# A change to a kernel

A Trainium2 kernel in raw Bass. Each change is traced through the code before it is run; then its result is given, and at the end why.

## The inputs

From the reference program:

~~~python
D_MODEL = 1024
BATCH = 1
SEQ = 256
DEPTH = 2
N_EVEN = (DEPTH + 1) // 2
N_ODD = DEPTH // 2
DN_ALPHA = (2.0 * DEPTH) ** 0.25
DN_BETA = (8.0 * DEPTH) ** -0.25
LN_EPS = 1e-5
NEG = -1e30
Q_BLOCK = 128
GM_WIDTH = D_MODEL // 2
GM_GROUPS = 4
GM_GROUP_DIM = GM_WIDTH // GM_GROUPS
GM_CHUNK = 128
MLA_HEADS = 8
MLA_NOPE = 64
MLA_ROPE = 32
MLA_V = 64
MLA_Q_RANK = D_MODEL // 4
MLA_KV_RANK = D_MODEL // 8
ROPE_BASE = 10000.0
AB_IN = 2 * GM_WIDTH + MLA_Q_RANK + MLA_KV_RANK + MLA_ROPE
AB_MIX = GM_WIDTH + MLA_HEADS * MLA_V
AB_SPLITS = (GM_WIDTH, 2 * GM_WIDTH, 2 * GM_WIDTH + MLA_Q_RANK,
             2 * GM_WIDTH + MLA_Q_RANK + MLA_KV_RANK)
NSA_HEADS = 16
NSA_GROUPS = 2
NSA_HPG = NSA_HEADS // NSA_GROUPS
NSA_DH = 64
NSA_CMP_LEN = 32
NSA_CMP_STRIDE = 16
NSA_CMP_HIDDEN = 256
NSA_SEL_LEN = 64
NSA_TOPK = 8
NSA_SEL_QBLOCK = 64
NSA_WINDOW = 512
NSA_BRANCHES = 3
NSA_KV = NSA_GROUPS * NSA_DH
C_MIX = NSA_HEADS * NSA_DH
NSA_FORCE = 1e4
MOE_GROUPS = 4
def setup_inputs(seed=0):
    out = dict(first_inputs(seed))
    for name, value in second_inputs(seed + 1).items():
        if name != "x":
            out[name + "_2"] = value
    return out
def setup_inputs(seed=0):
    import zlib
    import numpy as np
    out = dict(_drawn_inputs(seed))
    spreads = {}
    factors = {'ab_gm_ln_b': 7.038,
     'ab_mla_q_norm': 5.566,
     'ab_mla_kv_norm': 3.625,
     'c_cmp_pos': 3.972,
     'c_gate_b': 5.108,
     'moe_b_rg': 5.027,
     'moe_b_re': 5.488,
     'norm_mix_2': 7.652,
     'norm_ffn_2': 3.483,
     'attn_q_norm_2': 8.0,
     'attn_k_norm_2': 8.0,
     'moe_b_rg_2': 7.678,
     'moe_b_re_2': 6.547,
     'final_norm_2': 2.834}
    for name, (base, spread) in spreads.items():
        noise = np.random.default_rng([zlib.crc32(name.encode()), seed]).standard_normal(out[name].shape)
        drawn = base * np.exp(spread * noise) if base else spread * noise
        out[name] = __import__('jax').numpy.asarray(drawn.astype(out[name].dtype))
    for name, factor in factors.items():
        out[name] = (out[name] * factor).astype(out[name].dtype)
    return out
~~~

## The kernel

This version passes the check below. Parts that the changes do not touch are left out, as marked.

~~~python
from contextlib import ExitStack
import numpy as np
import concourse.bass as bass
from concourse import mybir
F32 = mybir.dt.float32
I32 = mybir.dt.int32
ALU = mybir.AluOpType
ACT = mybir.ActivationFunctionType
AX = mybir.AxisListType
P = 128
D = 1024
TOK = 256
TT = TOK // P
KC = D // P
NEG = -1e30
RING = 6
# ... lines 17 to 30 left out
LN_EPS, RMS_EPS = 1e-5, 1e-6
CONSTS = 9
class Phase:
    def __init__(self, kind, layer, fn=0):
        self.kind, self.layer, self.fn = kind, layer, fn
        self.slot0 = 0
        self.moe = 0
        self.xt = 0
        self.h = 0
        self.ln = 0
# ... lines 41 to 47 left out
def build_model(nc, a, out, plan):
    with ExitStack() as ctx:
        def sb(name, shape, dt=F32):
            return ctx.enter_context(nc.sbuf_tensor(name, shape, dt))
        def sem(name):
            return ctx.enter_context(nc.semaphore(name))
# ... lines 54 to 57 left out
        gain = sb("gain", [P, D])
        shift = sb("shift", [P, D])
        mod = sb("mod", [P, 6 * D])
        mod_rows = sb("mod_rows", [P, 512])
        select = sb("select", [P, 16])
# ... lines 63 to 68 left out
        before = sb("before", [P, P])
# ... lines 70 to 77 left out
        acc = ctx.enter_context(nc.psum_tensor("acc", [P, TT, D], F32))
        pa = ctx.enter_context(nc.psum_tensor("pa", [P, 2, 512], F32))
        pb = ctx.enter_context(nc.psum_tensor("pb", [P, 2, 512], F32))
# ... lines 81 to 84 left out
        freed = sem("slot_freed")
        h_ready = sem("h_ready")
        xt_ps = sem("xt_ps")
        xt_ready = sem("xt_ready")
# ... lines 89 to 94 left out
        ln_used = sem("ln_used")
# ... lines 96 to 98 left out
        small = sem("small_loaded")
        out_done = sem("out_done")
        phase_done = sem("phase_done")
# ... lines 102 to 106 left out
        class Link:
            def __init__(self, eng, s):
                self.eng, self.s, self.n = eng, s, 0
            def __call__(self, ins):
                self.n += 1
                ins.then_inc(self.s, 1)
                self.eng.wait_ge(self.s, self.n)
        def slot_wait(eng, q):
            eng.wait_ge(full[q % RING], FILL * (q // RING + 1))
        def slot_fill(sp, q, parts):
            if q >= RING:
                sp.wait_ge(freed, q - RING + 1)
            for dst, src in parts:
                sp.dma_start(dst, src).then_inc(full[q % RING], 16)
        def bc(v, shape):
            return v.to_broadcast(shape)
# ... lines 123 to 140 left out
        def input_wait(eng, ph, t=TT - 1):
            if ph.h == 0:
                eng.wait_ge(x_loaded, 16)
                eng.wait_ge(consts, CONSTS)
            else:
                eng.wait_ge(h_ready, TT * (ph.h - 1) + t + 1)
        def transpose_tensor(pe, src, ph=None):
            for t in range(TT):
                if ph:
                    input_wait(pe, ph, t)
                dst = by_chunk((pa, pb)[t])
# ... lines 152 to 154 left out
        def transpose_scalar(act, n, dst):
            act.wait_ge(xt_ps, 2 * n + 1)
            nc.scalar.copy(dst[:, :, 0:P], by_chunk(pa)).then_inc(xt_ready, 1)
        def transpose_vector(dve, n, dst):
            dve.wait_ge(xt_ps, 2 * n + 2)
            nc.vector.tensor_copy(dst[:, :, P:TOK], by_chunk(pb)).then_inc(xt_ready, 1)
        def gain_pool(pool, n, g, b=None):
            if n:
                pool.wait_ge(ln_used, n)
            if b is None:
                pool.dma_start(gain[:, :], g.partition_broadcast(P)).then_inc(ln_loaded, 32)
                return
            pool.dma_start(gain[:, :], g.partition_broadcast(P)).then_inc(ln_loaded, 16)
            pool.dma_start(shift[:, :], b.partition_broadcast(P)).then_inc(ln_loaded, 16)
# ... lines 169 to 175 left out
        def pow_pool(pool, cols, eps=None):
            n = served.next()
            pool.wait_ge(var_ready, n)
            x = stat[:, cols]
            if eps is not None:
                nc.gpsimd.tensor_scalar(x, x, eps, None, ALU.add).then_inc(eps_added, 1)
                pool.wait_ge(eps_added, n)
            else:
                pool.sem_inc(eps_added, 1)
            nc.gpsimd.tensor_tensor(x, x, half[:, 0:cols.stop - cols.start], ALU.pow).then_inc(rstd_ready, 1)
        def tile_pows(pool, eps):
            for t in range(TT):
                pow_pool(pool, slice(32 + t, 33 + t), eps)
        def rstd_wait(dve, ahead=0):
            for _ in range(ahead + 1):
                n = awaited.next()
            dve.wait_ge(rstd_ready, n)
        def ln_vector(dve, ph, link, mixed=False):
            dve.wait_ge(ln_loaded, 32 * (ph.ln + 1))
            v = nc.vector
            for t in range(TT):
# ... lines 197 to 200 left out
                link(v.scalar_tensor_tensor(x, x, ALPHA, acc[:, t, :], ALU.mult, ALU.add))
# ... lines 202 to 205 left out
                v.tensor_scalar(stat[:, 32 + t:33 + t], mv[:, 1:2], LN_EPS, None, ALU.add).then_inc(var_ready, 1)
                link(v.scalar_tensor_tensor(x, x, mv[:, 0:1], gain[:, :], ALU.subtract, ALU.mult))
                rstd_wait(dve)
                v.scalar_tensor_tensor(x, x, stat[:, 32 + t:33 + t], shift[:, :], ALU.mult, ALU.add).then_inc(h_ready, 1)
                dve.wait_ge(h_ready, TT * ph.lnh + t + 1)
            dve.sem_inc(ln_used, 1)
        junk = work[:, 9200:9200 + D]
        def mod_of(i):
            return mod[:, i * D:(i + 1) * D]
        def square_scalar(act, x, col, to=junk):
            nc.scalar.activation(to, x, ACT.Square, scale=float(D) ** -0.5, accum_out=stat[:, col:col + 1]).then_inc(squared, 1)
            act.wait_ge(squared, squares.next())
            act.sem_inc(var_ready, 1)
        def squares_scalar(act, first, to=junk):
            for t in range(TT):
                act.wait_ge(x_ready, first + t + 1)
                square_scalar(act, X[:, t, :], 32 + t, to)
        def scale_vector(dve, ln, link, which):
            dve.wait_ge(ln_loaded, 32 * (ln + 1))
            link(nc.vector.scalar_tensor_tensor(shift[:, :], mod_of(which + 1), 1.0, gain[:, :], ALU.add, ALU.mult))
        def modulate_vector(dve, link, which, t, h):
            v = nc.vector
            link(v.tensor_tensor(HM[:, t, :], X[:, t, :], shift[:, :], ALU.mult))
            rstd_wait(dve)
            v.scalar_tensor_tensor(HM[:, t, :], HM[:, t, :], stat[:, 32 + t:33 + t], mod_of(which), ALU.mult, ALU.add).then_inc(h_ready, 1)
            dve.wait_ge(h_ready, h)
        def gated_vector(dve, link, which, t, n):
            link(nc.vector.tensor_tensor(HM[:, t, :], acc[:, t, :], mod_of(which)[:, :], ALU.mult))
            nc.vector.tensor_tensor(X[:, t, :], X[:, t, :], HM[:, t, :], ALU.add).then_inc(x_ready, 1)
# ... lines 235 to 240 stand in the diff
                gated_vector(dve, link, 2, t, ph.x0 + t + 1)
                modulate_vector(dve, link, 3, t, TT * (nxt.h - 1) + t + 1)
            dve.sem_inc(ln_used, 1)
        area = Area(work)
        m_xg = XT[:, :, 0:P]
        m_p = area.take(TT, P)
        m_pw = area.take(TT, P)
# ... lines 248 to 268 left out
        def moe_names(ph):
            if ph.fn == FN1:
                return a["moe_w_gate"][ph.layer], a["moe_w_up"][ph.layer], a["moe_w_down"][ph.layer]
            return a["moe_w1_2"][ph.layer], a["moe_w3_2"][ph.layer], a["moe_w2_2"][ph.layer]
        def router_pool(pool, ph):
# ... lines 274 to 276 left out
            for lo, hi, n in ((0, NG, "g"), (NG, NG + NE, "e")):
                pool.dma_start(wr[:, :, lo:hi], a[f"moe_w_r{n}{s}"][ph.layer].rearrange("(k p) n -> p k n", p=P)).then_inc(wr_loaded, 16)
                pool.dma_start(br[:, lo:hi], a[f"moe_b_r{n}{s}"][ph.layer].partition_broadcast(P)).then_inc(wr_loaded, 16)
        def router_tensor(pe, ph):
            pe.wait_ge(xt_ready, 2 * (ph.xt + 1))
# ... lines 282 to 303 left out
        def router_vector(dve, ph, link):
            v = nc.vector
            def first_of(out_, x, m, iv, tmp, n):
                link(v.tensor_tensor(tmp, x, bc(m.unsqueeze(2), [P, TT, n]), ALU.is_equal))
                link(v.scalar_tensor_tensor(tmp, tmp, -64.0, bc(iv.unsqueeze(1), [P, TT, n]), ALU.mult, ALU.add))
                link(v.tensor_reduce(m_s[:, 15, :], tmp, AX.X, ALU.min))
                link(v.tensor_tensor(out_, tmp, bc(m_s[:, 15, :].unsqueeze(2), [P, TT, n]), ALU.is_equal))
            dve.wait_ge(logits_done, ph.moe + 1)
            link(v.tensor_tensor(m_log, pa[:, :, 0:NG + NE], bc(br[:, :].unsqueeze(1), [P, TT, NG + NE]), ALU.add))
# ... lines 313 to 318 left out
            v.tensor_tensor(m_g[1], lg, bc(gmax.unsqueeze(2), [P, TT, NG]), ALU.subtract).then_inc(rexp_in, 1)
# ... lines 320 to 329 left out
            v.tensor_tensor(m_a, o1, o2, ALU.add).then_inc(assign_ready, 1)
# ... lines 331 to 348 left out
            dve.sem_inc(extra_ready, 1)
        def round_sync(sp, ph, g, wait_free, fills, slot_of, inc):
# ... lines 351 to 355 left out
            for i in range(n):
                dst = slot_of(i)
                wait_free(i)
                if i < n - n_down:
                    for m, w in enumerate((gate, up)):
                        src = w[ex].rearrange("j (c p r) f -> c p j (r f)", p=P, r=rows)[i]
                        sp.dma_start(dst[:, m * SLOT // 2:(m + 1) * SLOT // 2].rearrange("p (j f) -> p j f", j=SIDE), src).then_inc(fills(i), inc)
                else:
                    for m in range(2):
                        c = i - (n - n_down)
                        src = down[bass.ds(g * SIDE + m * 2, 2), c * P:(c + 1) * P, :].rearrange("j p f -> p j f")
                        sp.dma_start(dst[:, m * SLOT // 2:(m + 1) * SLOT // 2].rearrange("p (j f) -> p j f", j=2), src).then_inc(fills(i), inc)
# ... lines 368 to 420 left out
        def round_scalar(act, ph, r, t, freed_up, freed_all):
            fn = ph.fn
            act.wait_ge(r["gathered"], t + 1 + START)
            nc.scalar.copy(m_xg[:, 0:4, :], pa[:, 0, :].rearrange("p (k c) -> p k c", c=P)).then_inc(r["xg_copied"], 1)
# ... lines 425 to 427 left out
            nc.scalar.copy(m_yg[:, 0:4, :], pa[:, 0, :].rearrange("p (k c) -> p k c", c=P)).then_inc(r["y_copied"], 1)
        def round_vector(dve, ph, r, t, g, freed_all):
# ... lines 430 to 437 left out
            v.tensor_tensor(one, bc(iota[:, :].unsqueeze(1).unsqueeze(1), shape),
                            bc(m_rank[:, :, ex].unsqueeze(3), shape), ALU.is_equal).then_inc(r["p_ready"], 1)
            dve.wait_ge(r["p_ready"], t + 1 + START)
            dve.wait_ge(r["pwt_ps"], t + START)
            v.tensor_tensor(gated, one, bc(m_w[:, :, ex].unsqueeze(3), shape), ALU.mult).then_inc(r["pw_ready"], 1)
# ... lines 443 to 453 left out
        def moe_sync(sp, ph):
            n = moe_slots(ph.fn)
            with sp.Fori(0, ROUNDS) as g:
                def wait_free(i):
                    sp.wait_ge(freed, ph.slot0 + g * n + i - RING + 1)
                round_sync(sp, ph, g, wait_free, lambda i: full[(ph.slot0 + i) % RING],
# ... lines 460 to 472 left out
        def moe_tensor(pe, ph):
            n = moe_slots(ph.fn)
            router_tensor(pe, ph)
            with pe.Fori(0, ROUNDS) as g:
                def wait_full(i):
                    q = ph.slot0 + i
                    pe.wait_ge(full[q % RING], g * (FILL * (n // RING)) + FILL * (q // RING + 1))
                round_tensor(pe, ph, R[0], g + ROUNDS * ph.moe, wait_full, (freed, 1),
                             lambda i: ring[:, (ph.slot0 + i) % RING, :])
# ... lines 482 to 493 left out
        def moe_other(eng, ph, body, last=False):
            n = moe_slots(ph.fn)
            up = n - ph.fn // P
            with eng.Fori(0, ROUNDS) as g:
                body(R[0], g + ROUNDS * ph.moe, g,
                     lambda e: e.wait_ge(freed, ph.slot0 + g * n + up),
                     lambda e: e.wait_ge(freed, ph.slot0 + g * n + n))
            if last:
                eng.wait_ge(R[0]["added"], ROUNDS * (ph.moe + 1) + START)
            eng.wait_ge(extra_ready, ph.moe + 1)
            more = eng.value_load(extra_i[0:1, ph.moe, 0:1], min_val=0, max_val=MAXPASS - 1)
            base = eng.value_load(extra_i[0:1, ph.moe, 1:2], min_val=0, max_val=4 * (MAXPASS - 1))
            unit = UNITS // n
            with eng.If(more > 0):
                eng.wait_ge(R[0]["added"], ROUNDS * (ph.moe + 1) + START)
                eng.wait_ge(R[0]["rank_next"], ROUNDS * (ph.moe + 1) + START)
                with eng.Fori(0, more) as ps:
                    with eng.Fori(0, ROUNDS) as g:
# ... lines 512 to 515 left out
            if last:
                eng.wait_ge(R[1]["added"], (base + more) * ROUNDS + START)
        def tables_pool(pool, link):
# ... lines 519 to 522 left out
            g.memset(mod_rows[:, :], 0.0).then_inc(consts, 1)
# ... lines 524 to 535 left out
            link(g.tensor_scalar(thresh[:, :], thresh[:, :], 1.0, float(CAP), ALU.add, ALU.mult))
            g.memset(extra_f[:, :], 0.0).then_inc(consts, 1)
        MODC = 6 * D // 512
        CTXC = 2 * D // 512
        area = Area(work)
        area.at = 8208
        d_cond = area.take(KC, CAP)
        d_raw = area.take(2 * KC)
        d_sel = work[:, 6144:6144 + (MODC + CTXC) * P].rearrange("p (n c) -> p n c", c=P)
        c_mod = work[:, 9200:9200 + 2 * D]
# ... lines 546 to 551 stand in the diff
            done = 0
            for l in range(layer + 1):
                for m in range(n % 2, MODC if l < layer else n + 1, 2):
                    done += 32 if l == 0 and m < CTXC else 16
            return done
        def d_part(n, early):
            return work[:, 5120 + n % 2 * 512:5632 + n % 2 * 512] if n >= early else XT[:, 2 * (n % 2):2 * (n % 2) + 2, :].rearrange("p k c -> p (k c)")
        def w_mod_sync(sp, ph, layer):
            w = a["w_mod_2"][layer]
            for n in range(MODC):
                q = ph.slot_mod + n
                dst = ring[:, q % RING, :].rearrange("p (k c) -> p k c", k=KC)
                src = w[:, n * 512:(n + 1) * 512].rearrange("(k p) c -> p k c", p=P)
                slot_fill(sp, q, [(dst[:, 0:4, :], src[:, 0:4, :]), (dst[:, 4:8, :], src[:, 4:8, :])])
        def cond_pool(pool, layer):
            pool.dma_start(d_raw, a["cond"]).then_inc(small, 16)
        def cond_vector(dve, layer):
            nc.vector.memset(d_cond, 0.0).then_inc(cond_ready, 1)
        def cond_scalar(act, ph, layer):
            act.wait_ge(small, ph.small)
            act.wait_ge(cond_ready, layer + 1)
            nc.scalar.activation(d_cond[:, :, 0:2], d_raw.rearrange("p (c k) -> p k c", c=2), ACT.Silu).then_inc(cond_silu, 1)
        def block_tensor(pe, ph, layer, n):
            if n == 0:
                pe.wait_ge(cond_silu, layer + 1)
            else:
                pe.wait_ge(part_copied, MODC * layer + n)
# ... lines 579 to 585 left out
            last.then_inc(freed, 1)
        def block_scalar(act, ph, layer, n, early):
            act.wait_ge(freed, ph.slot_mod + n + 1)
            if n >= 2:
                act.wait_ge(rows_moved[n % 2], rows_count(layer, n - 2))
            nc.scalar.copy(d_part(n, early), d_bank).then_inc(part_copied, 1)
        def rows_pool(pool, layer, early):
            if layer:
                pool.wait_ge(row_ps, MODC + CTXC)
            pool.dma_start(mod_rows[64:64 + MODC, :], a["b_mod_2"][layer].rearrange("(n c) -> n c", c=512)).then_inc(bias_loaded, 16)
            for n in range(MODC):
                pool.wait_ge(part_copied, MODC * layer + n + 1)
                part = d_part(n, early)
# ... lines 599 to 634 stand in the diff
            for i in range(n):
                dst = ring[:, (q0 + i) % RING, 0:kk * width].rearrange("p (k c) -> p k c", k=kk)
                src = weights_of(w, slice(0, width), kk, i)
                h = kk // 2
                slot_fill(sp, q0 + i, [(dst[:, 0:h, :], src[:, 0:h, :]), (dst[:, h:kk, :], src[:, h:kk, :])])
        area = Area(work)
        area.at = 6144
# ... lines 642 to 649 left out
        CAUSAL = dict(e=t_e, rows=[(0, 0, P), (512, 2, TOK)], blocks=[(0, 0), (P, 512), (2 * P, P), (3 * P, 512 + TOK), (512, 512 + P), (512 + P, 512 + TOK + P)])
        WHOLE = dict(e=HM, rows=[(0, 0, 512)], blocks=[(b * P, b * P) for b in range(8)])
        def pair_rows(v, lo, w):
            return v[:, lo:lo + 2 * w].rearrange("p (u w) -> p u w", u=2)
        def att_tensor(pe, ph, sp):
            n0, n = ph.att0, ph.natt
            for i in range(n + 3):
                if i < n:
                    if i >= 2:
                        pe.wait_ge(s_exp, n0 + i - 1)
                    for dst, lhs, rhs in sp["scores"](i, s_banks(i)):
                        last = nc.tensor.matmul(dst, lhs, rhs, start=True, stop=True)
                    last.then_inc(s_done, 1)
                j = i - 2
                if 0 <= j < n:
# ... lines 665 to 667 left out
                    for dst, src in sp["blocks"]:
                        last = nc.tensor.transpose(acc[:, 1, dst:dst + P], sp["e"][:, j % 2, src:src + P], ident[:, :])
                    last.then_inc(s_pt, 1)
                j = i - 3
                if j >= 0:
# ... lines 673 to 676 left out
                    for dst, lhs, rhs, first, end in sp["values"](j, sp["pt"][:, j % 2, :]):
                        last = nc.tensor.matmul(dst, lhs, rhs, start=first, stop=end, skip_group_check=True)
# ... lines 679 to 681 left out
        def att_scalar(act, ph, sp):
            n0, n = ph.att0, ph.natt
            w = len(sp["blocks"]) * P
            for i in range(n + 3):
                if i < n:
# ... lines 687 to 690 left out
                    for lo, k, width in sp["rows"]:
                        for u in range(2):
                            c = slice(lo + u * width, lo + (u + 1) * width)
# ... lines 694 to 697 left out
                if 0 <= j < n:
# ... lines 699 to 701 left out
                    nc.scalar.copy(sp["pt"][:, j % 2, 0:w], acc[:, 1, 0:w]).then_inc(s_ptc, 1)
                j = i - 3
                if j >= 0 and j % sp["per_pair"] == sp["per_pair"] - 1:
                    act.wait_ge(s_pv, n0 + j + 1)
                    nc.scalar.copy(sp["out"][:, j // sp["per_pair"], :], acc[:, 0, 0:TOK]).then_inc(s_out, 1)
                if sp["extra"]:
                    sp["extra"](act, i)
        def att_vector(dve, ph, sp):
            n0, n = ph.att0, ph.natt
            v = nc.vector
            for i in range(n + 1):
                if i < n:
# ... lines 714 to 723 left out
                    for lo, k, width in sp["rows"]:
                        last = v.tensor_reduce(t_m[:, i % 2, k:k + 2], pair_rows(flat, lo, width), AX.X, ALU.max, negate=True)
                    last.then_inc(s_max, 1)
                j = i - 1
                if j >= 0:
# ... lines 729 to 736 left out
                    for lo, k, width in sp["rows"]:
                        x = pair_rows(sp["e"][:, j % 2, :], lo, width)
                        last = v.tensor_tensor(x, x, bc(t_s[:, j % 2, k:k + 2].unsqueeze(2), [P, 2, width]), ALU.mult)
                    last.then_inc(s_norm, 1)
        def out_tensor(pe, ph, q0):
            pe.wait_ge(s_out, ph.out0 + ph.nout)
            for t in range(TT):
                for c in range(KC):
# ... lines 745 to 750 left out
                    if c == 3 and t == 1:
                        last.then_inc(freed, 1)
                if t == 0:
                    last.then_inc(mix_done, 1)
            last.then_inc(freed, 1)
            pe.wait_ge(freed, q0 + 2)
            pe.sem_inc(mix_done, 1)
# ... lines 758 to 760 left out
        g_cx = area.take(TT, D)
# ... lines 762 to 765 left out
        g_tmp = area.take(D)
# ... lines 767 to 772 left out
        cx_ready, kt_cleared, q_copied = sem("context_ready"), sem("keys_cleared"), sem("q_copied")
        qk_ready, qkt_ps, qkt_copied = sem("qk_ready"), sem("qkt_ps"), sem("qkt_copied")
        G_EARLY = 8
        def gqa_spec(extra=None):
            def scores(i, banks):
                pair, t = i // TT, i % TT
                for u, keys in enumerate((g_kte, g_kto)):
# ... lines 780 to 784 left out
                    for u in range(2):
                        yield (acc[u * HD:(u + 1) * HD, 0, t * P:(t + 1) * P], g_v[:, b, j * HD:(j + 1) * HD],
                               weights[:, (4 * u + b) * P:(4 * u + b + 1) * P], b == 0, b == 3)
            return dict(WHOLE, scores=scores, values=values, masked=False, gate=None, per_pair=TT, extra=extra, out=XT,
                        pt=work[:, 0:2048].rearrange("p (a c) -> p a c", a=2))
        def gqa_sync(sp, ph):
            stream_sync(sp, a["attn_w_qkv_2"][0], ph.slot0, 4, 2, D + 2 * NKV * HD)
# ... lines 792 to 808 stand in the diff
            pool.wait_ge(kt_cleared, 2)
            pow_pool(pool, slice(0, 48))
            rows_pool(pool, 1, G_EARLY)
        def gqa_tensor(pe, ph):
            transpose_tensor(pe, HM, ph)
            pe.wait_ge(cx_ready, 1)
            pe.wait_ge(xt_ready, 2 * (ph.xt + 1))
            transpose_tensor(pe, g_cx)
            pe.wait_ge(xt_ready, 2 * (ph.xt + 2))
            for k in range(KC):
                q = ph.slot0 + k // 2
# ... lines 820 to 822 left out
                for t in range(TT):
                    fl = dict(start=(k == 0), stop=(k == KC - 1))
# ... lines 825 to 827 left out
                    nc.tensor.matmul(pa[:, t, :], lat, w[:, D:D + 512], **fl)
                    last = nc.tensor.matmul(pb[:, t, :], g_hct[:, k, t * P:(t + 1) * P], w[:, D:D + 512], **fl)
                if k % 2:
                    last.then_inc(freed, 1)
# ... lines 832 to 834 left out
            pe.wait_ge(part_copied, MODC + G_EARLY)
# ... lines 836 to 840 left out
            for j in range(NKV):
                for t in range(4):
                    last = nc.tensor.transpose((pa, pb)[j // 2][:, j % 2, t * P:(t + 1) * P],
                                               work[:, (t * NKV + j) * P:(t * NKV + j + 1) * P], ident[:, :])
            last.then_inc(qkt_ps, 1)
            pe.wait_ge(qkt_copied, 2)
            pe.wait_ge(kt_cleared, 2)
# ... lines 848 to 856 stand in the diff
            act.wait_ge(freed, ph.slot0 + 4)
            for t in range(TT):
                last = nc.scalar.copy(HM[:, t, :], acc[:, t, :])
            last.then_inc(q_copied, 1)
            for n in range(G_EARLY):
                block_scalar(act, ph, 1, n, G_EARLY)
            for n in (G_EARLY - 2, G_EARLY - 1):
                act.wait_ge(rows_moved[n % 2], rows_count(1, n))
            act.wait_ge(qkt_ps, 1)
            nc.scalar.mul(g_q[:, 0:4, :], acc[:, 0, :].rearrange("p (k c) -> p k c", c=TOK), HD ** -0.5)
            nc.scalar.copy(g_kte[0:HD, 0:2, :], pa[0:HD, :, :])
            nc.scalar.copy(g_kto[HD:P, 0:2, :], pa[HD:P, :, :]).then_inc(qkt_copied, 1)
            att_scalar(act, ph, gqa_spec(lambda e, i: G_EARLY <= i + G_EARLY - 3 < MODC and block_scalar(e, ph, 1, i + G_EARLY - 3, G_EARLY)))
        def gqa_vector(dve, ph, link):
# ... lines 871 to 882 stand in the diff
            dve.sem_inc(cx_ready, 1)
            transpose_vector(dve, ph.xt, XT)
            transpose_vector(dve, ph.xt + 1, g_hct)
            dve.wait_ge(freed, ph.slot0 + 4)
            for i, bank in enumerate((pa, pb)):
                link(v.tensor_copy(g_v[:, 2 * i:2 * i + 2, :], bank[:, :, 256:512]))
# ... lines 889 to 892 left out
            sq = g_tmp.rearrange("p (h e) -> p h e", e=HD)
            for i, x in enumerate(rows):
                link(v.tensor_tensor(sq, x, x, ALU.mult))
                link(v.tensor_reduce(stat[:, 16 * i:16 * i + 16], sq, AX.X, ALU.add))
            link(v.tensor_scalar(stat[:, 0:48], stat[:, 0:48], 1.0 / HD, RMS_EPS, ALU.mult, ALU.add))
            dve.sem_inc(var_ready, 1)
            rstd_wait(dve)
            for i, x in enumerate(rows):
                link(v.tensor_tensor(x, x, bc(stat[:, 16 * i:16 * i + 16].unsqueeze(2), [P, 16, HD]), ALU.mult))
                link(v.tensor_tensor(x, x, bc(g_gain[:, i // 2, :].unsqueeze(1), [P, 16, HD]), ALU.mult))
            for t in range(TT):
                for x in (rows[t], keys[:, t * NKV:(t + 1) * NKV, :]):
# ... lines 905 to 907 left out
                    cos, sin = (bc(g_rope[:, t, s, :, :].unsqueeze(1), [P, n, 2, 16]) for s in range(2))
                    u1, u2 = (g_tmp[:, o:o + 32 * n].rearrange("p (h a e) -> p h a e", h=n, a=2) for o in (0, 512))
# ... lines 910 to 914 left out
                    link(v.tensor_tensor(x2, x2, u1, ALU.add))
            link(v.tensor_copy(work[:, 0:2048].rearrange("p (n u e) -> p n u e", u=2, e=HD)[:, :, 1, :], keys))
            dve.sem_inc(qk_ready, 1)
# ... lines 918 to 923 left out
        GD = D // 4
        area = Area(work)
        f_tab_flat = area.take(2, 4 * TOK)
        f_tab = f_tab_flat.rearrange("p t (s n) -> p t s n", s=4)
        f_a = area.take(KC, 2 * TOK)
        f_ps, f_copied, f_done = sem("dft_ps"), sem("dft_copied"), sem("dft_done")
# ... lines 930 to 936 stand in the diff
        def fourier_tensor(pe, ph):
            input_wait(pe, ph)
            pe.wait_ge(small, ph.small)
            for c in range(KC):
                if c >= 4:
                    pe.wait_ge(f_copied, c - 3)
# ... lines 943 to 951 left out
                        last = nc.tensor.matmul(acc[:, c // 4, (c % 4) * TOK:(c % 4 + 1) * TOK], f_tab[:, i, 2 + s, (c % 2) * P:(c % 2 + 1) * P],
                                                f_a[:, 2 * g + i, s * TOK:(s + 1) * TOK], start=(i + s == 0), stop=(i + s == 2))
            last.then_inc(f_done, 1)
            out_tensor(pe, ph, ph.slot0)
        def fourier_scalar(act, ph):
            act.wait_ge(f_done, 1)
# ... lines 958 to 963 stand in the diff
            dve.sem_inc(ln_used, 1)
            for c in range(KC):
                dve.wait_ge(f_ps, c + 1)
                v.tensor_copy(f_a[:, c, :], (pa, pb)[c // 2 % 2][:, c % 2, :]).then_inc(f_copied, 1)
            dve.wait_ge(f_done, 1)
            v.tensor_copy(XT[:, 4:8, :], acc[:, 1, :].rearrange("p (k c) -> p k c", c=TOK)).then_inc(s_out, 1)
# ... lines 970 to 972 left out
        GW = D // 2
        NGM = GW // P
        QR, KVR = D // 4, D // 8
        LAT = QR + KVR + ROPE
        AB_IN = 2 * GW + LAT
        wide = Area(mod)
# ... lines 979 to 1021 left out
        def ab_spec():
# ... lines 1023 to 1033 left out
            return dict(CAUSAL, scores=scores, values=values, masked=True, gate=None, per_pair=1, extra=None, out=XT[:, NGM:KC, :],
# ... lines 1035 to 1038 left out
        def ab_pool(pool, ph):
# ... lines 1040 to 1048 left out
        def ab_tensor(pe, ph):
            transpose_tensor(pe, X, ph)
            pe.wait_ge(xt_ready, 2 * (ph.xt + 1))
            for k in range(KC):
# ... lines 1053 to 1064 left out
                if k % 2:
                    last.then_inc(freed, 1)
# ... lines 1067 to 1107 left out
        def ab_scalar(act, ph):
            for dst, src in (
# ... lines 1110 to 1115 left out
                act.dma_start(dst, src).then_inc(b_small, 16)
            act.dma_start(gain[:, 0:GW], a["ab_gm_ln_g"][0].partition_broadcast(P)).then_inc(b_small, 16)
            act.dma_start(gain[:, GW:D], a["ab_gm_ln_b"][0].partition_broadcast(P)).then_inc(b_small, 16)
# ... lines 1119 to 1122 left out
            act.wait_ge(freed, ph.slot0 + 4)
# ... lines 1124 to 1127 left out
            nc.scalar.copy(b_latt, pb[:, :, :].rearrange("p a (m c) -> p (a m) c", m=2)[:, 0:3, :]).then_inc(latt_copied, 1)
# ... lines 1129 to 1132 left out
            nc.scalar.copy(b_vals, pa[:, :, :]).then_inc(up_copied, 1)
# ... lines 1134 to 1138 left out
        def ab_vector(dve, ph, link):
# ... lines 1140 to 1154 left out
            dve.sem_inc(ang_ready, 1)
# ... lines 1156 to 1158 left out
            dve.sem_inc(ws_ready, 1)
            dve.wait_ge(freed, ph.slot0 + 4)
# ... lines 1161 to 1178 left out
            v.tensor_scalar(stat[:, 0:6], stat[:, 0:6], LN_EPS, None, ALU.add).then_inc(var_ready, 1)
            rstd_wait(dve)
# ... lines 1181 to 1184 left out
            dve.sem_inc(lat_ready, 1)
# ... lines 1186 to 1190 left out
            dve.sem_inc(vn_ready, 1)
# ... lines 1192 to 1207 left out
            dve.sem_inc(gm_read, 1)
            link(v.tensor_tensor(y, y, b_u, ALU.mult))
            dve.sem_inc(s_out, 1)
# ... lines 1211 to 1219 left out
            dve.sem_inc(b_qk, 1)
# ... lines 1221 to 1226 left out
        SH, SG, SD = 16, 2, 64
# ... lines 1228 to 1263 left out
        def nsa_spec(extra=None):
# ... lines 1265 to 1269 left out
            def values(i, weights):
                pair, br = i // 2, i % 2
                g = 2 * pair // (SH // SG)
                dst = [acc[u * SD:(u + 1) * SD, 0, 0:TOK] for u in range(2)]
# ... lines 1274 to 1290 left out
        def nsa_pool(pool, ph):
            pool.wait_ge(phase_done, ph.i)
            for dst, src in ((n_w2[:, 0, :, :], a["c_w_ck2"][0].rearrange("(c p) n -> p c n", p=P)),
                             (n_w2[:, 1, :, :], a["c_w_cv2"][0].rearrange("(c p) n -> p c n", p=P)),
                             (n_pos, a["cmp_pos_cols"]), (n_gb, a["c_gate_b"][0].partition_broadcast(P))):
                pool.dma_start(dst, src).then_inc(small, 16)
# ... lines 1297 to 1309 left out
        def nsa_tensor(pe, ph):
            transpose_tensor(pe, X, ph)
            pe.wait_ge(xt_ready, 2 * (ph.xt + 1))
            def w_of(k):
                return ring[:, (ph.slot0 + k // 2) % RING, 0:2 * C_IN].rearrange("p (k c) -> p k c", k=2)[:, k % 2, :]
            for k in range(KC):
                if k % 2 == 0:
                    slot_wait(pe, ph.slot0 + k // 2)
# ... lines 1318 to 1336 left out
            for k in range(KC):
# ... lines 1338 to 1340 left out
                if k % 2:
                    last.then_inc(freed, 1)
            pe.wait_ge(n_ftr, 1)
            for i in range(2):
                slot_wait(pe, ph.slot0 + 4 + i)
# ... lines 1346 to 1348 left out
                last.then_inc(freed, 1)
# ... lines 1350 to 1356 left out
            pe.wait_ge(small, ph.small)
# ... lines 1358 to 1388 left out
        def nsa_scalar(act, ph):
# ... lines 1390 to 1397 left out
            act.wait_ge(freed, ph.slot0 + 6)
# ... lines 1399 to 1406 left out
            for t in range(TT):
                act.wait_ge(n_tps, t + 1)
                nc.scalar.copy(n_pct[0:NB, 0:8, t * P:(t + 1) * P], acc[0:NB, 0, :].rearrange("p (h c) -> p h c", c=P)).then_inc(n_tcp, 1)
            att_scalar(act, ph, nsa_spec(lambda e, i: N_EARLY <= i + N_EARLY - 3 < MODC and block_scalar(e, ph, 0, i + N_EARLY - 3, N_EARLY)))
        def nsa_vector(dve, ph, link):
# ... lines 1412 to 1415 left out
            for u in range(2):
                r = slice(u * SD, (u + 1) * SD)
                last = v.tensor_copy(n_kt[r, u, :, :, :], pa[r, :, :].rearrange("p i (g c) -> p i g c", g=SG))
            last.then_inc(n_second, 1)
            dve.wait_ge(small, ph.small)
            for i in range(2):
                for g in range(SG):
                    seen = pb[:, i, g * TOK:(g + 1) * TOK]
                    src = bass.AP(seen.tensor, seen.offset, [list(seen.ap[0]), [2, CC], [CS, NB]])
                    last = v.tensor_tensor(n_ft[:, i, :, g * NB:(g + 1) * NB], src, bc(n_pos[:, i * CC:(i + 1) * CC].unsqueeze(2), [P, CC, NB]), ALU.add)
            last.then_inc(n_ftr, 1)
            dve.wait_ge(freed, ph.slot0 + 4)
# ... lines 1428 to 1431 left out
            v.tensor_tensor(n_gate, n_v[:, :, 3 * P:VW], bc(n_gb.unsqueeze(1), [P, TT, 3 * SH]), ALU.add).then_inc(n_gin, 1)
# ... lines 1433 to 1440 left out
            for t in range(TT):
                for u in range(2):
                    half_n = SH // 2 * NB
                    last = v.scalar_tensor_tensor(n_e[:, t, u::2, :], pa[:, u, t * half_n:(t + 1) * half_n].rearrange("p (h n) -> p h n", n=NB),
                                                  1.0, bc(n_shut[:, t, :].unsqueeze(1), [P, SH // 2, NB]), ALU.mult, ALU.add)
            link(last)
            link(v.tensor_reduce(n_max, n_e, AX.X, ALU.max))
            v.tensor_tensor(n_e, n_e, bc(n_max.unsqueeze(3), [P, TT, SH, NB]), ALU.subtract).then_inc(n_xin, 1)
            dve.wait_ge(n_xout, 1)
            link(v.tensor_reduce(n_sum, n_e, AX.X, ALU.add))
# ... lines 1451 to 1453 left out
            link(v.tensor_tensor(n_e, n_e, bc(n_sum.unsqueeze(3), [P, TT, SH, NB]), ALU.mult))
            link(v.tensor_tensor(n_e, n_e, bc(n_open.unsqueeze(2), [P, TT, SH, NB]), ALU.mult))
            dve.sem_inc(n_pr, 1)
# ... lines 1457 to 1462 left out
        last_ph = plan[-1]
        final = last_ph.kind not in ("ab", "nsa") and last_ph.fn != FN1
        @block.sync
        def _(sp):
            if plan[0].kind == "moe":
                for s in full:
                    sp.sem_inc(s, FILL)
            sp.dma_start(X[:, :, :], a["x"].rearrange("(t p) d -> p t d", p=P)).then_inc(x_loaded, 16)
            sp.dma_start(select[:, :], a["mod_select"]).then_inc(select_loaded, 16)
            for ph in plan:
                if ph.kind != "mod":
                    dict(ab=ab_sync, nsa=nsa_sync, gqa=gqa_sync, fourier=fourier_sync, moe=moe_sync)[ph.kind](sp, ph)
            sp.wait_ge(phase_done, len(plan) + final)
# ... lines 1476 to 1478 left out
        def _(pool):
            tables_pool(pool, Link(pool, poo))
            for ph in plan:
                if ph.kind == "moe":
                    router_pool(pool, ph)
                    if ph.fn == FN1:
                        gain_pool(pool, ph.ln, a["ln2_g"][ph.layer], a["ln2_b"][ph.layer])
# ... lines 1486 to 1493 stand in the diff
        @block.tensor
        def _(pe):
            if plan[0].kind == "moe":
                pe.sem_inc(freed, RING)
            pe.sem_inc(xfreed, CREDIT)
            for r in R:
                for s in r.values():
                    pe.sem_inc(s, START)
            for ph in plan:
                if ph.kind == "moe":
                    transpose_tensor(pe, source(ph), ph)
                    moe_tensor(pe, ph)
                else:
                    dict(ab=ab_tensor, nsa=nsa_tensor, mod=mod_tensor, gqa=gqa_tensor, fourier=fourier_tensor)[ph.kind](pe, ph)
        @block.scalar
        def _(act):
            for ph in plan:
                if ph.kind == "moe":
                    if ph.fn == FN2:
                        squares_scalar(act, ph.x0 - TT)
                    transpose_scalar(act, ph.xt, XT)
                    router_scalar(act, ph)
                    moe_other(act, ph, lambda r, t, g, up, every: round_scalar(act, ph, r, t, up, every))
                else:
                    dict(ab=ab_scalar, nsa=nsa_scalar, mod=mod_scalar, gqa=gqa_scalar, fourier=fourier_scalar)[ph.kind](act, ph)
            if final:
                squares_scalar(act, last_ph.x0)
        @block.vector
        def _(dve):
            link = Link(dve, vec)
            dve.wait_ge(x_loaded, 16)
            dve.wait_ge(consts, CONSTS)
            dve.wait_ge(select_loaded, 16)
            for ph in plan:
                if ph.kind == "moe":
# ... lines 1529 to 1541 stand in the diff
            if final:
                dve.wait_ge(ln_loaded, 32 * (last_ph.ln + 2))
                for t in range(TT):
                    rstd_wait(dve)
                    link(nc.vector.scalar_tensor_tensor(X[:, t, :], X[:, t, :], stat[:, 32 + t:33 + t], gain[:, :], ALU.mult, ALU.mult))
                dve.sem_inc(phase_done, 1)
def make_plan(kinds):
    plan = []
    slot = RING if kinds[0][0] == "moe" else 0
    moe = xt = h = ln = small = att = out_ = masked = rows = mix = x = 0
    for i, (kind, layer, fn) in enumerate(kinds):
        ph = Phase(kind, layer, fn)
        ph.i = i
        block1 = kind in ("ab", "nsa") or fn == FN1
        if not block1 and kind != "mod":
            h += 1
        ph.slot0, ph.moe, ph.xt, ph.h, ph.ln, ph.att0, ph.out0, ph.masked0 = slot, moe, xt, h, ln, att, out_, masked
        ph.natt = {"ab": 4, "nsa": 16, "gqa": 16}.get(kind, 0)
        ph.slot_mod = slot + {"nsa": 6, "gqa": 4}.get(kind, 0)
# ... lines 1561 to 1567 stand in the diff
        xt += {"mod": 0, "fourier": 0, "gqa": 2}.get(kind, 1)
# ... lines 1569 to 1575 stand in the diff
        mix += kind in ("ab", "nsa", "gqa", "fourier")
        if block1:
            x = TT
        ph.x0 = x
        x += 0 if block1 or kind == "mod" else TT
        plan.append(ph)
    return plan
# ... lines 1583 to 1603 left out
KINDS = [("ab", 0, 0), ("moe", 0, FN1), ("nsa", 1, 0), ("moe", 1, FN1),
         ("mod", 0, 0), ("gqa", 0, 0), ("moe", 0, FN2), ("mod", 1, 0), ("fourier", 1, 0), ("moe", 1, FN2)]
AS_THEY_ARE = """ab_w_in ab_gm_ln_g ab_gm_ln_b ab_gm_ws ab_gm_bs ab_mla_q_norm ab_mla_kv_norm ab_mla_w_uq ab_mla_w_uk
ab_mla_w_uv ab_w_o c_w_in c_w_ck1 c_w_ck2 c_w_cv1 c_w_cv2 c_gate_b c_w_o moe_w_rg moe_b_rg moe_w_re moe_b_re
moe_w_gate moe_w_up moe_w_down ln1_g ln1_b ln2_g ln2_b ctx_2 w_mod_2 b_mod_2 norm_mix_2 norm_ffn_2 attn_w_qkv_2
attn_q_norm_2 attn_k_norm_2 attn_w_o_2 fourier_w_o_2 moe_w_rg_2 moe_b_rg_2 moe_w_re_2 moe_b_re_2 moe_w1_2 moe_w3_2
moe_w2_2 final_norm_2""".split()
def kernel(**inputs):
# ... lines 1612 to 1615 left out
    given["x"] = np.ascontiguousarray(inputs["x"]).reshape(TOK, D)
# ... lines 1617 to 1623 left out
    a = {n: nc.dram_tensor(f"in_{n}", v.shape, mybir.dt.from_np(v.dtype), kind="ExternalInput").ap() for n, v in given.items()}
    out = nc.dram_tensor("out", (TOK, D), F32, kind="ExternalOutput").ap()
    build_model(nc, a, out, make_plan(KINDS))
    r = run_bass_kernel_spmd(nc, [{f"in_{n}": v for n, v in given.items()}], core_ids=[0])
    return r.results[0]["out"].reshape(1, TOK, D)
~~~

## The check

Each version is built for the chip and then run in the instruction-level simulator with its race detector on. The run must end, and the outputs must be finite and agree with the reference within bounds. A version can fail by a data race, a semaphore race, a deadlock, NaN or inf, wrong values, a read of memory that it has not written, or a refusal by the build. The simulator fills memory that was never written with NaN and refuses most reads of bytes that still belong to an earlier tile.

## Change 1, to the kernel above

~~~diff
--- before.py
+++ after.py
@@ -235,6 +235,7 @@
             dve.wait_ge(x_ready, n)
         def mixed_vector(dve, ph, link):
             nxt = plan[ph.i + 1]
+            dve.wait_ge(row_copied, ph.rows0)
             scale_vector(dve, nxt.ln, link, 3)
             for t in range(TT):
                 dve.wait_ge(mix_done, TT * ph.mix + t + 1)
@@ -546,6 +547,7 @@
         d_bank = acc[:, 0, 512:D]
         cond_ready, cond_silu = sem("cond_ready"), sem("cond_silu")
         part_copied, row_ps, row_copied, sel_ready = sem("part_copied"), sem("row_ps"), sem("row_copied"), sem("selectors_ready")
+        work_free = sem("work_free")
         bias_loaded = sem("bias_loaded")
         rows_moved = [sem(f"rows_moved{i}") for i in range(2)]
         def rows_count(layer, n):
@@ -599,36 +601,41 @@
                 pool.dma_start(mod_rows[4 * n:4 * n + 4, :], part[0:P:CAP, :]).then_inc(rows_moved[n % 2], 16)
                 if layer == 0 and n < CTXC:
                     pool.dma_start(mod_rows[48 + 4 * n:52 + 4 * n, :], part[1:P:CAP, :]).then_inc(rows_moved[n % 2], 16)
+        N_SHIFT_SCALE = 4
         def mod_blocks(ph):
-            return list(range(MODC)) + (list(range(MODC, MODC + CTXC)) if ph.layer == 0 else [])
+            return [*range(N_SHIFT_SCALE), *(range(MODC, MODC + CTXC) if ph.layer == 0 else ()), *range(N_SHIFT_SCALE, MODC)]
         def mod_bank(i):
             return (pa, pb)[i // 2 % 2][:, i % 2, :]
+        def mod_pool(pool, ph):
+            pool.wait_ge(work_free, ph.layer + 1)
+            for lo, hi in ((0, N_SHIFT_SCALE), (N_SHIFT_SCALE, MODC + CTXC)):
+                nc.gpsimd.tensor_copy(d_sel[:, lo:hi, :], bc(select[:, lo:hi].unsqueeze(2), [P, hi - lo, P])).then_inc(sel_ready, 1)
         def mod_tensor(pe, ph):
-            pe.wait_ge(phase_done, ph.i)
-            pe.wait_ge(sel_ready, ph.layer + 1)
             pe.wait_ge(bias_loaded, 16 * (ph.layer + 1))
             for n in (MODC - 2, MODC - 1):
                 pe.wait_ge(rows_moved[n % 2], rows_count(ph.layer, n))
-            for n in mod_blocks(ph):
-                if n >= 4:
-                    pe.wait_ge(row_copied, ph.rows0 + n - 3)
-                nc.tensor.matmul(mod_bank(n), d_sel[:, n, :], mod_rows[:, :], start=True, stop=True).then_inc(row_ps, 1)
-        def mod_copy(eng, copy, ph, u):
-            for n in mod_blocks(ph):
-                if n % 2 == u:
-                    eng.wait_ge(row_ps, ph.rows0 + n + 1)
-                    if n:
-                        eng.wait_ge(row_copied, ph.rows0 + n)
-                    dst = mod[:, n * 512:(n + 1) * 512] if n < MODC else c_mod[:, (n - MODC) * 512:(n - MODC + 1) * 512]
-                    copy(dst, mod_bank(n)).then_inc(row_copied, 1)
+            blocks = mod_blocks(ph)
+            for i, n in enumerate(blocks):
+                if i == 0 or i == N_SHIFT_SCALE:
+                    pe.wait_ge(sel_ready, 2 * ph.layer + 1 + (i > 0))
+                if i >= 4:
+                    pe.wait_ge(row_copied, ph.rows0 + i - 3)
+                nc.tensor.matmul(mod_bank(i), d_sel[:, n, :], mod_rows[:, :], start=True, stop=True).then_inc(row_ps, 1)
+            pe.wait_ge(row_copied, ph.rows0 + len(blocks))
         flat_xt = XT[:, 0:4, :].rearrange("p k c -> p (k c)")
         def mod_scalar(act, ph):
-            squares_scalar(act, ph.x0 - TT, flat_xt)
-            mod_copy(act, nc.scalar.copy, ph, 1)
-        def mod_vector(dve, ph, link):
-            nc.vector.tensor_copy(d_sel, bc(select[:, :].unsqueeze(2), [P, MODC + CTXC, P])).then_inc(sel_ready, 1)
-            mod_copy(dve, nc.vector.tensor_copy, ph, 0)
-            dve.wait_ge(row_copied, ph.rows0 + len(mod_blocks(ph)))
+            for i, n in enumerate(mod_blocks(ph)):
+                if ph.layer == 1 and i == N_SHIFT_SCALE:
+                    squares_scalar(act, ph.x0 - TT, flat_xt)
+                act.wait_ge(row_ps, ph.rows0 + i + 1)
+                dst = mod[:, n * 512:(n + 1) * 512] if n < MODC else c_mod[:, (n - MODC) * 512:(n - MODC + 1) * 512]
+                nc.scalar.copy(dst, mod_bank(i)).then_inc(row_copied, 1)
+                if ph.layer == 0 and n == MODC + CTXC - 1:
+                    act.wait_ge(small, plan[ph.i + 1].small)
+                    for t in range(TT):
+                        square_scalar(act, g_cx[:, t, :], 34 + t, flat_xt)
+            if ph.layer == 0:
+                squares_scalar(act, ph.x0 - TT, flat_xt)
         def weights_of(w, cols, kk, i):
             return w[i * kk * P:(i + 1) * kk * P, cols].rearrange("(k p) c -> p k c", p=P)
         def stream_sync(sp, w, q0, n, kk, width):
@@ -792,17 +799,17 @@
             w_mod_sync(sp, ph, 1)
             stream_sync(sp, a["attn_w_o_2"][0], ph.slot_mod + MODC, 2, 4, D)
         def gqa_pool(pool, ph):
-            pool.wait_ge(phase_done, ph.i - 1)
             pool.dma_start(g_cx, a["ctx_2"][0].rearrange("(t p) d -> p t d", p=P)).then_inc(small, 16)
             pool.dma_start(g_rope_flat, a["rope_axes"].rearrange("(t p) e -> p t e", p=P)).then_inc(small, 16)
             pool.dma_start(g_gain[:, 0, :], a["attn_q_norm_2"][0].partition_broadcast(P)).then_inc(small, 16)
             pool.dma_start(g_gain[:, 1, :], a["attn_k_norm_2"][0].partition_broadcast(P)).then_inc(small, 16)
             cond_pool(pool, 1)
-            gain_pool(pool, ph.ln, a["norm_mix_2"][ph.layer])
+            pool.dma_start(g_tmp, a["norm_mix_2"][ph.layer].partition_broadcast(P)).then_inc(small, 16)
+            for t in range(TT):
+                pow_pool(pool, slice(34 + t, 35 + t), RMS_EPS)
             tile_pows(pool, RMS_EPS)
-            for t in range(TT):
-                pow_pool(pool, slice(34 + t, 35 + t), RMS_EPS)
-            pool.wait_ge(freed, ph.slot0 + 4)
+            pool.wait_ge(cx_ready, 1)
+            pool.wait_ge(xt_ready, 2 * ph.xt + 1)
             nc.gpsimd.memset(g_kte[HD:P, :, :], 0.0).then_inc(kt_cleared, 1)
             pool.wait_ge(kt_cleared, 1)
             nc.gpsimd.memset(g_kto[0:HD, :, :], 0.0).then_inc(kt_cleared, 1)
@@ -848,9 +855,6 @@
             att_tensor(pe, ph, gqa_spec(lambda e, i: G_EARLY <= i + G_EARLY - 3 < MODC and block_tensor(e, ph, 1, i + G_EARLY - 3)))
             out_tensor(pe, ph, ph.slot_mod + MODC)
         def gqa_scalar(act, ph):
-            act.wait_ge(small, ph.small)
-            for t in range(TT):
-                square_scalar(act, g_cx[:, t, :], 34 + t, flat_xt)
             transpose_scalar(act, ph.xt, XT)
             transpose_scalar(act, ph.xt + 1, g_hct)
             cond_scalar(act, ph, 1)
@@ -871,12 +875,12 @@
             v = nc.vector
             cond_vector(dve, 1)
             dve.wait_ge(small, ph.small)
-            scale_vector(dve, ph.ln, link, 0)
+            dve.wait_ge(row_copied, ph.rows0 - MODC + N_SHIFT_SCALE)
+            link(v.scalar_tensor_tensor(shift[:, :], mod_of(1), 1.0, g_tmp, ALU.add, ALU.mult))
+            link(v.scalar_tensor_tensor(c_mod[:, D:], c_mod[:, D:], 1.0, g_tmp, ALU.add, ALU.mult))
+            rstd_wait(dve, 1)
             for t in range(TT):
                 modulate_vector(dve, link, 0, t, TT * (ph.h - 1) + t + 1)
-            link(v.scalar_tensor_tensor(c_mod[:, D:], c_mod[:, D:], 1.0, gain[:, :], ALU.add, ALU.mult))
-            dve.sem_inc(ln_used, 1)
-            rstd_wait(dve, 1)
             for t in range(TT):
                 link(v.tensor_tensor(g_cx[:, t, :], g_cx[:, t, :], c_mod[:, D:], ALU.mult))
                 link(v.scalar_tensor_tensor(g_cx[:, t, :], g_cx[:, t, :], stat[:, 34 + t:35 + t], c_mod[:, 0:D], ALU.mult, ALU.add))
@@ -930,7 +934,6 @@
         def fourier_sync(sp, ph):
             stream_sync(sp, a["fourier_w_o_2"][0], ph.slot0, 2, 4, D)
         def fourier_pool(pool, ph):
-            pool.wait_ge(phase_done, ph.i - 1)
             pool.dma_start(f_tab_flat, a["dft"].rearrange("(t p) n -> p t n", p=P)).then_inc(small, 16)
             gain_pool(pool, ph.ln, a["norm_mix_2"][ph.layer])
             tile_pows(pool, RMS_EPS)
@@ -958,6 +961,7 @@
             nc.scalar.copy(XT[:, 0:4, :], acc[:, 0, :].rearrange("p (k c) -> p k c", c=TOK)).then_inc(s_out, 1)
         def fourier_vector(dve, ph, link):
             v = nc.vector
+            dve.wait_ge(row_copied, ph.rows0 - MODC + N_SHIFT_SCALE)
             scale_vector(dve, ph.ln, link, 0)
             for t in range(TT):
                 modulate_vector(dve, link, 0, t, TT * (ph.h - 1) + t + 1)
@@ -1486,8 +1490,8 @@
                     else:
                         gain_pool(pool, ph.ln, a["norm_ffn_2"][ph.layer])
                     tile_pows(pool, None if ph.fn == FN1 else RMS_EPS)
-                elif ph.kind != "mod":
-                    dict(ab=ab_pool, nsa=nsa_pool, gqa=gqa_pool, fourier=fourier_pool)[ph.kind](pool, ph)
+                else:
+                    dict(ab=ab_pool, nsa=nsa_pool, mod=mod_pool, gqa=gqa_pool, fourier=fourier_pool)[ph.kind](pool, ph)
             if final:
                 gain_pool(pool, last_ph.ln + 1, a["final_norm_2"])
                 tile_pows(pool, RMS_EPS)
@@ -1529,13 +1533,15 @@
                     transpose_vector(dve, ph.xt, XT)
                     router_vector(dve, ph, link)
                     moe_other(dve, ph, lambda r, t, g, up, every: round_vector(dve, ph, r, t, g, every), last=True)
+                    if ph.i + 1 < len(plan) and plan[ph.i + 1].kind == "mod":
+                        dve.sem_inc(work_free, 1)
                     if ph.fn == FN1:
                         ln_vector(dve, ph, link)
                     else:
                         for t in range(TT):
                             gated_vector(dve, link, 5, t, ph.x0 + t + 1)
-                else:
-                    dict(ab=ab_vector, nsa=nsa_vector, mod=mod_vector, gqa=gqa_vector, fourier=fourier_vector)[ph.kind](dve, ph, link)
+                elif ph.kind != "mod":
+                    dict(ab=ab_vector, nsa=nsa_vector, gqa=gqa_vector, fourier=fourier_vector)[ph.kind](dve, ph, link)
                 dve.sem_inc(phase_done, 1)
                 if ph.i + 1 < len(plan) and ph.fn == FN1 and plan[ph.i + 1].kind == "mod":
                     dve.sem_inc(x_ready, TT)
@@ -1561,7 +1567,7 @@
         ph.rows0 = rows
         rows += {0: 16, 1: 12}[layer] if kind == "mod" else 0
         ph.nout = {"ab": 5, "nsa": 8, "gqa": 8, "fourier": 2}.get(kind, 0)
-        small += 16 * {"ab": 0, "nsa": 5, "moe": 0, "gqa": 5, "fourier": 1, "mod": 0}[kind]
+        small += 16 * {"ab": 0, "nsa": 5, "moe": 0, "gqa": 6, "fourier": 1, "mod": 0}[kind]
         ph.small = small
         slot += ph.slots()
         moe += kind == "moe"
@@ -1569,7 +1575,7 @@
         att += ph.natt
         out_ += ph.nout
         masked += ph.natt if kind in ("ab", "nsa") else 0
-        ln += {"mod": 0}.get(kind, 1)
+        ln += kind not in ("mod", "gqa")
         ph.lnh = h
         h += block1
         ph.mix = mix
~~~

### Trace

1. Hunks in order.
   - `mixed_vector`: gains a wait on `row_copied` for `ph.rows0`.
   - New semaphore `work_free`.
   - Mod phases: `mod_blocks` is reordered. `mod_pool` builds `d_sel` (work 6144:8192) on GpSimd. `mod_tensor` loses its `phase_done` wait and indexes banks by position. ScalarE makes every copy and squares the context (stat 34, 35).
   - `gqa_pool`: loses `phase_done`, loads the norm into `g_tmp`, takes the context pows first, and swaps `freed` for `cx_ready` and `xt_ready`.
   - `gqa_scalar` and `gqa_vector`: squares removed, `g_tmp` replaces `gain`, `rstd_wait(dve, 1)` moves up.
   - Fourier: one wait dropped on Pool, one added on VectorE.
   - Dispatch: VectorE raises `work_free` after `moe_other`.
   - Plan: `small` counts 6 for gqa, and `ln` skips gqa.

2. Block order. Layer 0 gives 0,1,2,3,12,13,14,15,4..11, and layer 1 gives 0..11. At i=0, PE waits `sel_ready` 1; at i=4 it waits 2. The pool copies cover columns 0:4 and then 4:16, so blocks 12..15 at i=4..7 are in the second copy. Layer 1 waits 3 and 4, matching two increments per layer. `select` is loaded before VectorE starts, and `work_free` carries that order to Pool.

3. PSUM banks. `mod_bank(i)` cycles through four banks. PE at i=4 waits `row_copied` rows0+1, which is the copy of i=0; at i=15 it waits rows0+12, the copy of i=11. Only ScalarE increments now, in its own order, so each count names one copy. The final PE wait of rows0+16 (or rows0+12) protects the later transposes into pa and pb.

4. Could the earlier mod matmuls overwrite banks that the MoE phase still reads? `work_free` follows the wait on `added`. Pool also serves both `ln_vector` pows before reaching `mod_pool`. `ln_vector` and `gated_vector` read `acc`, not pa or pb. No printed overlap.

5. Does layer 1 overwrite `mod` while phase 6 reads `mod_of(5)`, columns 5120:6144 (blocks 10, 11)? ScalarE writes blocks 0..3 (0:2048) first. At i=4, `squares_scalar` waits `x_ready`: x0 is 6 for phase 7, so first is 4 and the waits are 5 and 6, which are the two `gated_vector` increments of phase 6. Blocks 4..11 follow them. `mod_of(0)` and `mod_of(1)` were last read in phase 5. This closes.

6. Statistics order. For layer 0, ScalarE squares the context into 34, 35 after block 15 and X into 32, 33 at the end. Pool serves 34, 35, 32, 33. VectorE skips two with `rstd_wait(dve, 1)` and then waits once per tile in `modulate_vector`. All sides agree. The next `var_ready` increment by VectorE follows those waits, and the earlier ones from phase 3 were consumed by Pool before `mod_pool`. The ordering holds.

7. `small`: nsa adds 80. Gqa issues context, rope, two gains, cond and `g_tmp`, six transfers and 96, making 176. ScalarE waits for 176 inside phase 4; Pool issues all six before its next pow wait, so there is no cycle.

8. `ln`: the first four phases raise `ln_used` to 4. Phase 6 has ln 4 and loads gain for `mixed_vector` in phase 5, which waits 160 and raises it to 5. Fourier has ln 5, phase 9 has 6, and the final gain uses 7. The last wait is 32*8=256, against eight loads. This agrees.

9. `row_copied` thresholds. Gqa rows0 is 16 and the wait is 16-12+4=8: shift, scale and the four context blocks, exactly what is read. Fourier rows0 is 28 and the wait is 20, the first four of layer 1. `mixed_vector` waits 16 or 28, before it reads `mod_of(2)` to `mod_of(4)`.

10. XT as scratch. The context squares write `flat_xt` before the `x_ready` wait, but only after `row_ps` of i=7. By then PE has passed its MoE reads, and VectorE has raised `work_free`. The transposed HM data reaches XT only after the X statistics, so that is ordered too.

11. Work memory. `g_cx`, `g_rope_flat` and `f_tab_flat` are loaded after `mod_pool` has waited on `work_free`. The offsets of `g_tmp`, `g_kte` and `g_kto` are in lines left out, so their overlap with `d_sel` or `c_mod` cannot be decided.

12. The new Pool waits before the memsets: `pool.wait_ge(cx_ready, 1)`, then `pool.wait_ge(xt_ready, 2 * ph.xt + 1)`. Four earlier transposing phases give xt 4, so the threshold is 9. Who makes increment 9? `transpose_scalar` waits `xt_ps` 9, then increments `xt_ready`. `transpose_vector` waits `xt_ps` 10, copies pb and also increments `xt_ready`. Does anything order the two? PE raises `xt_ps` 9 before 10, but nothing makes VectorE wait for ScalarE's copy. `cx_ready` precedes VectorE's copy and says nothing about its completion. The Trainium skill's architecture overview says that engines run in parallel and synchronize only through semaphores. Either engine can therefore take the count from 8 to 9.

13. Does another wait remove the choice? Printed waits on `xt_ready` elsewhere use even totals, 2*(xt+1) or 2*(xt+2), where both increments are needed. The odd threshold is the only printed one that either engine alone can satisfy. As data ordering it may be harmless, since both routes lie behind PE's transposes and so behind the mod matmuls. As a semaphore wait, different unordered increments can meet it, which is the condition the check names.

14. Weighing: counts, banks, statistics and the gain ledger close. No data race or deadlock appears in the printed lines. The expected first failure is a semaphore race at `xt_ready` 9. The uncertainty is whether the detector objects to an ambiguous wait whose two sources both give the needed order. If it does not, the riskiest access is the earlier memset of `g_kte`, guarded by that wait and `cx_ready`.

Verdict before the run: it fails with a semaphore race (chance of passing: 47 in 100).

### Result

The version failed with a semaphore race.

~~~text
SemaphoreRace: Pool (I-1258) waits for semaphore $112 xt_ready >= 9, which can be met by Activation (I-5353) (incremented it to 9) and also by DVE (I-6777) (incremented it to 10): on hardware the wait may pass after either.
~~~

## Trying a fix

Step 12 found it: both copies of transpose four may raise `xt_ready` to 9, Activation (I-5353) or DVE (I-6777), so Pool (I-1258) waits on an ambiguous odd total. The repair needs an even total; `2 * (ph.xt + 2)` is one PE already waits for, and it also covers PE's reads of `g_cx`.

~~~diff
--- before.py
+++ after.py
@@ -810,5 +810,5 @@
             tile_pows(pool, RMS_EPS)
             pool.wait_ge(cx_ready, 1)
-            pool.wait_ge(xt_ready, 2 * ph.xt + 1)
+            pool.wait_ge(xt_ready, 2 * (ph.xt + 2))
             nc.gpsimd.memset(g_kte[HD:P, :, :], 0.0).then_inc(kt_cleared, 1)
             pool.wait_ge(kt_cleared, 1)
~~~

With `ph.xt` 4 the wait becomes 12, which needs both copies of both transposes. Increment 13 belongs to a later phase, behind PE's own wait for 12. No cycle appears: the transposes need only pows Pool has already served, and the memsets still precede the key copies. The remaining risk is left out: `g_kte` or `g_kto` may share bytes with `g_hct`, which the projections still read, or another fault may have been hidden. Chance of passing: 80 in 100.

The patched version passed the check.

The run confirms that a wait on 12 satisfies the check; the patched version was not run on a chip. "The repair needs an even total" holds only of waits on `xt_ready`: a count that PE alone raises would do as well. The patch cures the fault but adds order: 10 removes the ambiguity, because PE raises `xt_ps` for increments 11 and 12 only after its own wait for 10, and 12 also holds the memsets behind the context transposes. Whether 10 would do for the data too rests on the offsets of `g_kte` and `g_kto`, which are left out. No second place is printed.

## Why change 1 failed

The deciding rule, which the message applies: an increment that a wait did not count, but that could meet it in place of one it counted, must be ordered after the wait or after the increments that the wait counted. At 9 the wait counts one copy's increment, and the other copy's is ordered after neither. Before the change `freed`, at `ph.slot0 + 4`, held the memsets behind PE's projection work.

A chip would likely be unharmed: either copy follows `pe.wait_ge(row_copied, ph.rows0 + len(blocks))`, so all sixteen matmuls, and `cx_ready` stands. The offsets of `g_kte` and `g_kto` are left out, so bytes shared with `g_cx`, which PE reads only after its wait for 10, are not ruled out.

The trace in hindsight. The forecast was right, and by the reported cause. Step 12 decided it, and step 13 ruled out the even thresholds. The end of step 13 goes too far: the check names a semaphore race without its condition, and the condition it states would also fit a wait on 10, which needs both increments and is safe. Recounting 176 for `small`, 256 for the gain loads, 8 and 20 for `row_copied`, and 5 and 6 for `x_ready` gives the same numbers.

Step 11 rested on left-out offsets and left the overlap open. The patched version's pass shows only that the check found no fault there under a wait on 12. The failing result settles the doubt in step 14: the checker objects to the ambiguous wait, whatever order its two sources give the data. No second fault was named.

To carry over. When a wait or its count is changed, ask of each increment that the count leaves out whether it is ordered after the wait or after the increments that the wait counted; it races only if it is ordered after neither. A count that takes in only one of a pair of unordered copies can be met by either, even if both would protect the data.
